# A change to a kernel

A Trainium2 kernel in raw Bass. Each change is traced through the code before it is run; then its result is given, and at the end why.

## The inputs

From the reference program:

~~~python
D_MODEL = 1024
BATCH = 1
SEQ = 256
DEPTH = 1
MEM_LEN = 256
ROPE_THETA = 500000.0
EPS = 1e-6
NEG = -1e30
Q_BLOCK = 128
N_BRANCH = 3
BRANCH_WIDTH = 512
A_HEADS = 8
A_HEAD_DIM = 64
A_ROT = A_HEAD_DIM // 4
IDX_HEADS = 8
IDX_DIM = 64
IDX_ROT = IDX_DIM // 4
TOPK_MAX = 256
B_HEADS = 8
B_NOPE = 64
B_ROPE = 32
B_VDIM = 64
B_QK = B_NOPE + B_ROPE
B_Q_RANK = 384
B_KV_RANK = 256
M_HEADS = 4
M_HEAD_DIM = 128
SPLITS = (
    A_HEADS * A_HEAD_DIM,
    A_HEADS * A_HEAD_DIM,
    A_HEADS * A_HEAD_DIM,
    IDX_HEADS * IDX_DIM,
    IDX_DIM,
    IDX_HEADS,
    BRANCH_WIDTH,
    B_Q_RANK,
    B_KV_RANK,
    B_ROPE,
    BRANCH_WIDTH,
    M_HEADS * M_HEAD_DIM,
    BRANCH_WIDTH,
    N_BRANCH * D_MODEL,
)
D_IN = (4 * A_HEADS * A_HEAD_DIM + IDX_DIM + IDX_HEADS + BRANCH_WIDTH
        + B_Q_RANK + B_KV_RANK + B_ROPE + BRANCH_WIDTH
        + M_HEADS * M_HEAD_DIM + BRANCH_WIDTH + N_BRANCH * D_MODEL)
CHUNK = 64
DA_HEADS = 4
DA_QK_DIM = D_MODEL // 16
def setup_inputs(seed=0):
    out = dict(first_inputs(seed))
    for name, value in second_inputs(seed + 1).items():
        if name != "x":
            out[name + "_2"] = value
    return out
def setup_inputs(seed=0):
    import zlib
    import numpy as np
    out = dict(_drawn_inputs(seed))
    spreads = {}
    factors = {'g_qn_a': 4.446,
     'g_kn_a': 7.616,
     'g_cq': 5.809,
     'g_ckv': 5.054,
     'g_qn_b': 5.232,
     'g_kn_b': 5.168,
     'g_mem': 8.0,
     'g_qn_m': 6.777,
     'g_kn_m': 7.871,
     'da_out_norm_2': 2.77,
     'norm_cross_2': 8.0,
     'norm_mem_2': 4.029,
     'cross_q_norm_2': 8.0,
     'cross_k_norm_2': 5.317,
     'b_group_2': 28.64,
     'b_expert_2': 29.377,
     'gla_out_norm_2': 4.15,
     'norm_ffn_2': 8.0}
    for name, (base, spread) in spreads.items():
        noise = np.random.default_rng([zlib.crc32(name.encode()), seed]).standard_normal(out[name].shape)
        drawn = base * np.exp(spread * noise) if base else spread * noise
        out[name] = __import__('jax').numpy.asarray(drawn.astype(out[name].dtype))
    for name, factor in factors.items():
        out[name] = (out[name] * factor).astype(out[name].dtype)
    return out
~~~

## The kernel

This version passes the check below. Parts that the changes do not touch are left out, as marked.

~~~python
import math
from contextlib import ExitStack
import numpy as np
import concourse.bass as bass
from concourse import mybir
F32 = mybir.dt.float32
I32 = mybir.dt.int32
U32 = mybir.dt.uint32
ALU = mybir.AluOpType
ACT = mybir.ActivationFunctionType
AX_X = mybir.AxisListType.X
P = 128
D = 1024
S = 256
TT = S // P
KD = D // P
# ... lines 17 to 34 left out
GC_NORM, GC_MEM, GC_MIX, GC_CROSS, GC_MEM2, GC_FFN, GC_CQ, GC_CKV, GC_GATEB, GC_N = 0, 8, 16, 24, 32, 40, 48, 51, 53, 55
GB_A, GB_B, GB_M, GB_DA, GB_DAO, GB_GLAO, GB_X, GB_ROUTE, GB_LAM, GB_N = 0, 128, 320, 576, 704, 832, 960, 1472, 1508, 1764
def two_block_layer(nc, A, out):
    ctx = ExitStack()
    with ctx:
# ... lines 40 to 45 left out
        X = sb("X", TT * D)
        XT = sb("XT", KD * S)
        R1 = sb("R1", TT * D)
        R2 = sb("R2", KD * S)
# ... lines 50 to 52 left out
        ZT = sb("ZT", 3072)
        SQ = sb("SQ", 2048)
# ... lines 55 to 62 left out
        before = sb("before", P)
# ... lines 64 to 69 left out
        GB = sb("GB", GB_N)
# ... lines 71 to 77 left out
        SM, EX = SME[:, 0:1024], SME[:, 1024:2048]
# ... lines 79 to 83 left out
        RS = sb("RS", 32)
        SMALL = sb("SMALL", 80)
# ... lines 86 to 91 left out
        X3, R1v, R3v = v2(X), v2(R1), v2(R3)
        ZTv = v2(ZT)
        XT3, R2T = kt(XT[:, :], KD), kt(R2[:, :], KD)
# ... lines 95 to 164 left out
        rows_squared = sem("rows_squared")
        rows_normed = sem("rows_normed")
        heads_normed = sem("heads_normed")
# ... lines 168 to 277 left out
        def slot_of(name):
            c = chunk_at[name]
            width = chunks[c][1]
            k = SLOT // width
            return slots[c % RING][:, 0:k * width].rearrange("p (k n) -> p k n", k=k)
        acc_no, aux_no, aux_uses, last_job = {}, {}, [0] * 4, {}
        def wait_full(eng, key):
            if key in acc_no:
                n = acc_no[key]
                eng.wait_ge(acc_full[n % 2], n // 2 + 1)
                return ACC[n % 2]
            b, n = aux_no[key]
            eng.wait_ge(aux_full[b], n + 1)
            return AUX[b]
        def wait_drained(eng, key):
            if key in acc_no:
                n = acc_no[key]
                eng.wait_ge(acc_free[n % 2], n // 2 + 1)
            else:
                b, n = aux_no[key]
                eng.wait_ge(aux_free[b], n + 1)
        def free_sem(key):
            return acc_free[acc_no[key] % 2] if key in acc_no else aux_free[aux_no[key][0]]
# ... lines 301 to 308 left out
        first_unit, n_units = {}, 0
# ... lines 310 to 358 left out
        def _(pe):
            def acc(key):
                n = len(acc_no)
                acc_no[key] = n
                if n >= 2:
                    pe.wait_ge(acc_free[n % 2], n // 2)
                return ACC[n % 2], acc_full[n % 2]
            def aux(b, key):
                n = aux_uses[b]
                aux_uses[b] += 1
                aux_no[key] = (b, n)
                if n:
                    pe.wait_ge(aux_free[b], n)
                return AUX[b], aux_full[b]
            def wait_chunk(name):
                c = chunk_at[name]
                pe.wait_ge(slot_landed[c % RING], landed_value[c])
            def project(name, lhs, k=KD, a=0, width=512, key=None, between=None):
                wait_chunk(name)
                bank, full = acc(key or name)
                w = slot_of(name)
                for t in range(TT):
                    if t and between:
                        between()
                    for i in range(k):
                        mm = nc.tensor.matmul(bank[:, t * 512:t * 512 + width], lhs[:, i, t * P:(t + 1) * P],
                                              w[:, i, a:a + width], start=(i == 0), stop=(i == k - 1))
                mm.then_inc(full, 1)
                last_job[name] = key or name
            def project_t(name, rhs, tiles=4, m=P, between=None):
                wait_chunk(name)
                bank, full = acc(name)
                w = slot_of(name)
                for j in range(tiles):
                    if j == 2 and between:
                        between()
                    for i in range(KD):
                        mm = nc.tensor.matmul(bank[0:m, j * S:(j + 1) * S], w[:, i, j * P:j * P + m],
# ... lines 397 to 414 stand in the diff
                score, value, dims = branches[name]
                U = len(units[name])
                for s in range(a, U + 3 if b is None else b):
                    if s < U:
                        u = first_unit[name] + s
                        t, h = units[name][s]
                        nk = keys_of(t)
                        bank, full = aux(SB0 + u % 2, ("S", u))
                        for i in range(2):
                            mm = score(bank[:, i * nk:(i + 1) * nk], t, h, i, nk)
                        mm.then_inc(full, 1)
                    if 2 <= s < U + 2:
                        u = first_unit[name] + s - 2
                        t, h = units[name][s - 2]
                        nk = keys_of(t)
                        pe.wait_ge(normed, u + 1)
                        bank, full = aux(TB, ("T", u))
                        e = blocks(u, nk)
                        heads = 1 if name == "DA" else 2
                        for j in range(nk // P):
                            for i in range(heads):
                                mm = nc.tensor.transpose(bank[:, (j * heads + i) * P:(j * heads + i + 1) * P],
                                                         e[:, i, j * P:(j + 1) * P], ident[:, :])
                        mm.then_inc(full, 1)
                    if s >= 3:
                        u = first_unit[name] + s - 3
                        t, h = units[name][s - 3]
                        nk = keys_of(t)
                        wait_drained(pe, ("T", u))
                        bank, full = aux(OB, ("O", u))
                        p = buf(PT, u)
                        for d in range(dims):
                            for j in range(nk // P):
                                first, last = j == 0, j == nk // P - 1
                                if name == "DA":
                                    mm = nc.tensor.matmul(bank[:, 0:P], p[:, j * P:(j + 1) * P], value(j, h, d),
                                                          start=first, stop=last)
                                else:
                                    mm = nc.tensor.matmul(bank[:, d * 256:(d + 1) * 256], value(j, h, d),
                                                          p[:, j * 256:(j + 1) * 256], start=first, stop=last)
                        mm.then_inc(full, 1)
# ... lines 456 to 475 left out
            bank, full = aux(3, "gains")
            nc.tensor.transpose(bank[:, 0:GC_N], GR[:, :], ident[0:GC_N, 0:GC_N]).then_inc(full, 1)
# ... lines 478 to 505 left out
            for n in range(8):
                t, h = n // 4, n % 4
                nk = keys_of(t)
                bank, full = aux(n % 4, ("dots", n))
# ... lines 510 to 512 left out
                mm.then_inc(full, 1)
# ... lines 514 to 543 left out
            def end_b():
                attend("B", 8)
                pe.wait_ge(heads_normed, 5)
# ... lines 547 to 557 left out
            wait_drained(pe, ("O", first_unit["A"] + 7))
# ... lines 559 to 562 left out
            for n in (1, 2):
                project(f"gate{n}0", XT3)
                project(f"gate{n}1", XT3)
                wait_drained(pe, ("O", first_unit["ABM"[n]] + len(units["ABM"[n]]) - 1))
# ... lines 567 to 583 left out
            bank, full = acc("gate_z")
# ... lines 585 to 587 left out
            mm.then_inc(full, 1)
# ... lines 589 to 592 left out
            pe.wait_ge(heads_normed, 6)
# ... lines 594 to 598 left out
            for t in range(TT):
                bank, full = acc(("intra", t))
# ... lines 601 to 606 left out
                mm.then_inc(full, 1)
            bank, full = aux(3, "kend")
# ... lines 609 to 612 left out
            mm.then_inc(full, 1)
# ... lines 614 to 616 left out
            for c in range(3):
                bank, full = aux(c, ("state", c))
# ... lines 619 to 621 left out
                mm.then_inc(full, 1)
            project("dv", XT3)
            wait_drained(pe, ("intra", 1))
            wait_drained(pe, ("state", 2))
            for t in range(TT):
                bank, full = aux(3, ("gla", t))
                for h in range(4):
                    o = bank[:, h * P:(h + 1) * P]
                    nc.tensor.matmul(o, ATT[:, t, h, :], GV[:, t, h * P:(h + 1) * P], start=True, stop=False,
                                     skip_group_check=True)
                    for c in range(2):
                        if 2 * t + c:
                            mm = nc.tensor.matmul(bank[64 * c:64 * c + 64, h * P:(h + 1) * P],
                                                  QLZ[:, h, t * P + 64 * c:t * P + 64 * c + 64],
                                                  ST[:, 2 * t + c - 1, h // 2, :], start=False, stop=(c == 1),
                                                  skip_group_check=True)
                mm.then_inc(full, 1)
# ... lines 639 to 642 left out
            attend("DA", 0, 2)
            project("ckv2", R2T)
            attend("DA", 2, 8)
            def end_da():
                attend("DA", 8)
                pe.wait_ge(mix_ready, 1)
                for t in range(TT):
                    turn(2 * t + 1, ("mix", t, 1))
            project("ckv3", R2T, between=end_da)
            pe.wait_ge(heads_normed, 8)
# ... lines 653 to 694 stand in the diff
            mm.then_inc(full, 1)
            pe.wait_ge(route_ready, 1)
            bank, full = aux(1, "ranks")
            nc.tensor.matmul(bank[:, 0:32], before[:, :], R_sel[:, 0, :], start=True, stop=True)
            nc.tensor.matmul(bank[:, 32:64], before[:, :], R_sel[:, 1, :], start=True, stop=False)
# ... lines 700 to 707 stand in the diff
                                          start=True, stop=False, skip_group_check=True)
            mm.then_inc(moe_picks_turned, 1)
            def gather():
                for h in range(2):
                    for t in range(TT):
                        mm = nc.tensor.matmul(AUX[h][:, :], M_pick[:, t, :], ZTv[:, t, h * 512:(h + 1) * 512],
                                              start=(t == 0), stop=(t == TT - 1))
                mm.then_inc(moe_gathered, 1)
            def turn_input():
                for j in range(KD):
# ... lines 718 to 721 left out
            wait_drained(pe, "router")
# ... lines 723 to 726 left out
            with pe.Fori(0, PAIRS) as i:
# ... lines 728 to 730 left out
                for k in range(KD):
                    for e in range(2):
                        mm = nc.tensor.matmul(AUX[2][64 * e:64 * e + 64, :], M_xt[:, k, 64 * e:64 * e + 64],
                                              m_slot[e][:, k, :], start=(k == 0), stop=(k == KD - 1))
# ... lines 735 to 737 left out
                for k in range(KD):
                    for e in range(2):
                        mm = nc.tensor.matmul(AUX[3][64 * e:64 * e + 64, :], M_xt[:, k, 64 * e:64 * e + 64],
                                              m_slot[2 + e][:, k, :], start=(k == 0), stop=(k == KD - 1))
# ... lines 742 to 764 left out
                for t in range(TT):
                    for h in range(2):
                        mm = nc.tensor.matmul(ACC[t][:, h * 512:(h + 1) * 512], M_place[:, t * P:(t + 1) * P],
                                              M_o[:, h * 512:(h + 1) * 512], start=False, stop=False,
                                              skip_group_check=True)
# ... lines 770 to 772 left out
            with pe.If(fullest > CAP):
                pe.wait_ge(moe_input, PAIRS + 1)
                with pe.Fori(0, N_EXPERTS) as e:
                    for s in range(3):
                        pe.wait_ge(all_landed[s], e * 16 + 16)
                    for t in range(TT):
# ... lines 779 to 790 left out
                        for k in range(4):
                            for h in range(2):
                                mm = nc.tensor.matmul(ACC[t][:, h * 512:(h + 1) * 512], M_hidt[:, k, :],
                                                      g_down[:, k, h * 512:(h + 1) * 512], start=False, stop=False,
                                                      skip_group_check=True)
# ... lines 796 to 802 left out
        def _(sp):
            sp.dma_start(R1v, rows(A["mem"])).then_inc(mem_landed, 16)
            for dst, src in gains:
                sp.dma_start(dst, src).then_inc(gains_landed, 16)
            sp.dma_start(X3, rows(A["x"])).then_inc(x_landed, 16)
            for c, (name, width, parts) in enumerate(chunks):
                if c >= RING:
                    wait_full(sp, last_job[chunks[c - RING][0]])
                for first, src in parts:
                    k, n = src.shape[1], src.shape[2]
                    dst = slot_of(name)[:, 0:k, first:first + n]
                    sp.dma_start(dst, src).then_inc(slot_landed[c % RING], 16)
                if c == RING - 1:
                    for dst, src in small:
                        sp.dma_start(dst, src, allow_slow_non_contiguous=dst.dtype == I32).then_inc(small_landed, 16)
# ... lines 818 to 828 left out
            for name, a, b in (("w_group_2", 0, 4), ("w_expert_2", 4, 36)):
                sp.dma_start(kt(WR, KD)[:, :, a:b], A[name][0].rearrange("(k p) n -> p k n", p=P)).then_inc(router_landed, 16)
            for s in (4, 5):
                sp.dma_start(dsts[s], WD[s - 4].rearrange("(k p) n -> p k n", p=P)).then_inc(moe_landed[s], 16)
            for s in order:
                c = max(c for c in range(len(chunks)) if c % RING == s)
                wait_full(sp, last_job[chunks[c][0]])
                w = (WG, WG, WU, WU)[s]
                sp.dma_start(dsts[s], w[s % 2].rearrange("(k p) n -> p k n", p=P)).then_inc(moe_landed[s], 16)
            with sp.Fori(0, PAIRS - 1) as i:
                for group, used in enumerate((moe_gate, moe_up, moe_down)):
                    src = [expert_parts(2 * group + j, i * 2 + (2 + j)) for j in range(2)]
                    sp.wait_ge(used, i + 1)
                    for j in range(2):
                        sp.dma_start(dsts[2 * group + j], src[j]).then_inc(moe_landed[2 * group + j], 16)
            sp.wait_ge(flag_ready, 1)
            fullest = sp.value_load(FLAG[0:1, 0:1])
            with sp.If(fullest > CAP):
                sp.wait_ge(moe_down, PAIRS)
                for w, dst, landed in ((WG, m_slot[0], 0), (WU, m_slot[1], 1), (WD, g_down, 2)):
                    sp.dma_start(dst, w[0].rearrange("(k p) n -> p k n", p=P)).then_inc(all_landed[landed], 16)
# ... lines 850 to 861 left out
        def _(pool):
            steps = [0]
            def link(ins):
                steps[0] += 1
                ins.then_inc(pool_steps, 1)
                pool.wait_ge(pool_steps, steps[0])
# ... lines 868 to 892 left out
            g.tensor_scalar(pref[:, 8:12], iota[:, 0:4], -1.0, 4.0, ALU.mult, ALU.add).then_inc(consts_ready, 1)
# ... lines 894 to 922 left out
            pool.wait_ge(heads_normed, 3)
# ... lines 924 to 926 left out
            g.memset(SMALL[:, 72:73], 0.0).then_inc(roped, 1)
            pool.wait_ge(heads_normed, 4)
            for t in range(TT):
                rope(heads(PJ3, t, PJ_QA, 16, 64), t, 0, 8, 2, 16)
            g.memset(SMALL[:, 73:74], 0.0).then_inc(roped, 1)
            for k in range(2):
                wait_full(pool, ("O", first_unit["M"] + 2 + k))
# ... lines 934 to 942 left out
            g.tensor_tensor(QP, kt(GQ, 2), kt(EP, 2), ALU.mult)
            g.tensor_tensor(QN, kt(GQ, 2), kt(EN, 2), ALU.mult)
            g.tensor_tensor(KE, kt(GK, 2), kt(EE, 2), ALU.mult).then_inc(gla_products, 1)
        @block.scalar
        def _(act):
            a_ = nc.scalar
            steps = [0]
            def link(ins):
# ... lines 951 to 960 stand in the diff
            sq_calls = [0]
            def square_heads(src, dst, w):
                if sq_calls[0]:
                    act.wait_ge(squares_used, sq_calls[0])
                sq_calls[0] += 1
                a_.activation(dst, src, ACT.Square, scale=w ** -0.5).then_inc(squares_ready, 1)
            def drain(key, pairs):
                bank = wait_full(act, key)
                for dst, src in pairs:
                    last = a_.activation(dst, src(bank), ACT.Copy)
                last.then_inc(free_sem(key), 1)
            def by_token(T3, c, width=512):
                return [(T3[:, t, c:c + width], lambda b, t=t: b[:, t * 512:t * 512 + width]) for t in range(TT)]
            def drain_turned(key, dst, n, rows_=P):
                t = key[1]
                drain(key, [(dst[0:rows_, :, t * P:(t + 1) * P],
                             lambda b: b[0:rows_, 0:n * P].rearrange("p (k q) -> p k q", k=n))])
            def drain_padded(key, dst):
                t = key[1]
                view = dst.rearrange("p (h i) q -> p h i q", i=2)
                drain(key, [(view[64 * i:64 * i + 64, :, i, t * P:(t + 1) * P],
                             lambda b, i=i: b[64 * i:64 * i + 64, :].rearrange("p (k q) -> p k q", k=4)) for i in range(2)])
            def soften(name, a=0, b=None):
                U = len(units[name])
                for s in range(a, U + 2 if b is None else b):
                    if s < U:
                        u = first_unit[name] + s
# ... lines 988 to 994 left out
                    if s >= 2:
                        u = first_unit[name] + s - 2
                        nk = keys_of(units[name][s - 2][0])
                        n = nk if name == "DA" else 2 * nk
                        bank = wait_full(act, ("T", u))
                        if u >= 2:
                            wait_full(act, ("O", u - 2))
                        a_.activation(buf(PT, u)[:, 0:n], bank[:, 0:n], ACT.Copy).then_inc(free_sem(("T", u)), 1)
            act.wait_ge(consts_ready, 1)
            square_rows(0, R1v, R3v, [(mem_landed, 16)])
            act.wait_ge(rows_normed, 1)
# ... lines 1006 to 1008 left out
            drain("mk", by_token(R1v, 0))
            wait_drained(act, "mk")
            square_heads(R1v[:, :, 0:512], SQ[:, 0:1024].rearrange("p (t n) -> p t n", t=TT), 128)
            drain("mv", by_token(R1v, 512))
            drain("cq", by_token(PJ3, PJ_CQ, 384))
            drain("small", by_token(PJ3, PJ_KI, 360))
            wait_drained(act, "cq")
            wait_drained(act, "small")
            act.wait_ge(rows_normed, 4)
            for t in range(TT):
                for j, (c, w) in enumerate(((PJ_CQ, 384), (PJ_CKV, 256))):
                    junk = ((SM[:, 0:384], SM[:, 384:640]), (SM[:, 640:1024], EX[:, 768:1024]))[t][j]
                    last = a_.activation(junk, PJ3[:, t, c:c + w], ACT.Square, scale=w ** -0.5,
                                         accum_out=SMALL[:, 68 + 2 * t + j:69 + 2 * t + j])
            last.then_inc(rows_squared, 1)
            drain("qi", by_token(PJ3, PJ_QI))
            drain("uq0", by_token(QB, 0))
            drain("uq1", by_token(QB, 512, 256))
            wait_drained(act, "uq1")
            square_heads(QB, SQ[:, 0:1536].rearrange("p (t n) -> p t n", t=TT), 96)
            for g in range(2):
                drain(f"ukv{g}", [(T[:, t, 4 * g:4 * g + 4, :],
# ... lines 1031 to 1033 left out
            for t in range(TT):
                drain_padded(("qi", t), QPAD)
                drain(("ki", t), [(KIT[:, t * P:(t + 1) * P], lambda b: b[:, 0:P])])
            act.wait_ge(kb_joined, 1)
            square_heads(R2[:, 0:1536], SQ[:, 0:1536], 96)
            drain("qa", by_token(PJ3, PJ_QA))
            for n in range(8):
# ... lines 1041 to 1044 left out
                a_.activation(buf(SM, n)[:, 0:2 * nk], bank[:, 0:2 * nk], ACT.Relu).then_inc(free_sem(("dots", n)), 1)
            drain("ka", by_token(PJ3, PJ_KA))
# ... lines 1047 to 1049 left out
            drain("va", by_token(PJ3, PJ_VA))
            def tanh_of(key, dst, cols_=lambda b: b[:, :], done=None):
                bank = wait_full(act, key)
                a_.activation(dst, cols_(bank), ACT.Tanh, scale=0.5).then_inc(done or tanh_ready, 1)
# ... lines 1054 to 1060 left out
            drain("qm", by_token(PJ3, PJ_QM))
# ... lines 1062 to 1074 left out
            tanh_of("gate00", TH[0], by_half, free_sem("gate00"))
            soften("M", 0, 2)
            wait_drained(act, ("O", first_unit["M"] - 1))
            tanh_of("gate01", TH[1], by_half, free_sem("gate01"))
            soften("M", 2)
            for n in (1, 2):
                for h in range(2):
                    wait_drained(act, f"wb{n - 1}{h}")
                    tanh_of(f"gate{n}{h}", TH[h], by_half, free_sem(f"gate{n}{h}"))
            wait_drained(act, "wb21")
            act.wait_ge(rows_squared, 3)
            square_rows(2, R1v, R3v, [(mem2_landed, 16)])
            act.wait_ge(rows_normed, 6)
            square_rows(3, X3, ZTv, ["wout0", "wout1"])
            drain("ckv0", by_token(R1v, 0))
            drain("gr", [(GRT[:, :], lambda b: b[0:16, 0:S])])
            bank = wait_full(act, "gqk")
            a_.activation(GQ, bank[:, 0:512], ACT.Copy, scale=64 ** -0.5)
            a_.activation(GK, bank[:, 512:1024], ACT.Copy).then_inc(free_sem("gqk"), 1)
# ... lines 1094 to 1097 left out
            last.then_inc(free_sem("gate_z"), 1)
# ... lines 1099 to 1102 left out
            drain("dq", by_token(DQ, 0))
            drain("dk", by_token(DK, 0))
# ... lines 1105 to 1111 left out
            square_heads(PJ[:, 0:2048], SQ[:, :], 64)
            drain("gv", by_token(GV, 0))
            drain("ckv1", by_token(R1v, 512))
# ... lines 1115 to 1119 left out
            a_.activation(SMALL[:, 50:52], SMALL[:, 48:50], ACT.Exp).then_inc(lambda_exp, 1)
            tanh_of("gg", GG, by_half)
            drain("dv", by_token(DV, 0))
            act.wait_ge(heads_normed, 6)
            for t in range(TT):
                drain(("gla", t), [(OG[:, t, :], lambda b: b[:, :])])
            wait_drained(act, ("gla", 1))
            square_heads(OG, SQ[:, 0:1024].rearrange("p (t n) -> p t n", t=TT), 128)
# ... lines 1128 to 1130 left out
            drain("ckv2", by_token(R3v, 0))
            soften("DA", 2)
            for k in range(2):
                wait_drained(act, ("O", first_unit["C"] - 1 - k))
            square_heads(MIXA, SQ[:, 0:1024].rearrange("p (t n) -> p t n", t=TT), 128)
            for h in (1, 0):
                for t in range(TT):
                    drain_turned(("mix", t, h), XT3[:, 4 * h:4 * h + 4, :], 4)
            drain("ckv3", by_token(R3v, 512))
            square_heads(R1[:, :], SQ[:, :], 256)
# ... lines 1141 to 1158 stand in the diff
            for h in range(2):
                last = a_.activation(M_rows[:, h * 512:(h + 1) * 512], AUX[h][:, :], ACT.Copy)
            last.then_inc(moe_rows, 1)
            with act.Fori(0, PAIRS) as i:
                act.wait_ge(moe_gate, i + 1)
                a_.activation(M_th, AUX[2][:, :], ACT.Tanh, scale=0.5).then_inc(moe_tanh, 1)
                act.wait_ge(moe_gathered, i + 2)
                for h in range(2):
                    last = a_.activation(M_rows[:, h * 512:(h + 1) * 512], AUX[h][:, :], ACT.Copy)
# ... lines 1168 to 1183 left out
        def _(dve):
            v = nc.vector
            steps = [0]
            def link(ins):
                steps[0] += 1
                ins.then_inc(dve_steps, 1)
                dve.wait_ge(dve_steps, steps[0])
            def rsqrt(n, src):
                x, y, a, b = (NW[:, i * 32:i * 32 + n] for i in range(4))
                link(v.tensor_scalar(x, src, EPS, None, ALU.add))
                link(v.tensor_scalar(NWI[:, 0:n], x.bitcast(I32), 1, None, ALU.logical_shift_right))
                link(v.tensor_scalar(y.bitcast(I32), NWI[:, 0:n], -1.0, RSQRT_SEED, ALU.mult, ALU.add))
                for k in range(3):
                    link(v.tensor_tensor(a, y, y, ALU.mult))
                    link(v.scalar_tensor_tensor(out=b, in0=a, scalar=-0.5, in1=x, op0=ALU.mult, op1=ALU.mult))
                    dst = RS[:, 0:n] if k == 2 else y
                    link(v.scalar_tensor_tensor(out=dst, in0=b, scalar=1.5, in1=y, op0=ALU.add, op1=ALU.mult))
            def norm_rows(n, src, dst, squared):
                dve.wait_ge(rows_squared, squared)
# ... lines 1203 to 1210 stand in the diff
                        v.tensor_tensor(dst[:, 4 * h:4 * h + 4, t * P:(t + 1) * P],
                                        bank[:, :].rearrange("p (k q) -> p k q", k=4),
                                        GC[:, gain + 4 * h:gain + 4 * h + 4].unsqueeze(2).broadcast_to([P, 4, P]),
                                        ALU.mult).then_inc(free_sem(key), 1)
            sq_calls = [0]
            def norm_heads(squares, groups, w, apply, n_gains):
                sq_calls[0] += 1
                dve.wait_ge(squares_ready, sq_calls[0])
                v.tensor_reduce(MS[:, 0:groups], squares.rearrange("p (g w) -> p g w", g=groups), AX_X,
                                ALU.add).then_inc(squares_used, 1)
                dve.wait_ge(squares_used, sq_calls[0])
                rsqrt(groups, MS[:, 0:groups])
                apply()
            def scale_heads(view, c0, h):
                w = view.shape[2]
                return v.tensor_tensor(view, view, RS[:, c0:c0 + h].unsqueeze(2).broadcast_to([P, h, w]), ALU.mult)
            def gain_heads(view, c, factor=None):
                h, w = view.shape[1], view.shape[2]
                gb = GB[:, c:c + w].unsqueeze(1).broadcast_to([P, h, w])
                if factor is None:
                    return v.tensor_tensor(view, view, gb, ALU.mult)
                return v.scalar_tensor_tensor(out=view, in0=view, scalar=factor, in1=gb, op0=ALU.mult, op1=ALU.mult)
            def hv(ap, h):
                return ap.rearrange("p (h w) -> p h w", h=h)
            def mask_scores(name, u, t, h):
                nk = keys_of(t)
                bank = wait_full(dve, ("S", u))
                if u >= 4:
                    wait_full(dve, ("T", u - 4))
# ... lines 1240 to 1245 left out
                else:
                    ins = v.scalar_tensor_tensor(out=m, in0=b, scalar=scales[name],
                                                 in1=mask.unsqueeze(1).broadcast_to([P, 2, nk]), op0=ALU.mult, op1=ALU.add)
                ins.then_inc(free_sem(("S", u)), 1)
                wait_drained(dve, ("S", u))
                v.tensor_reduce(stat(u, 0), m, AX_X, ALU.max, negate=True).then_inc(masked, 1)
            def normalize(name, u, t, h):
# ... lines 1253 to 1256 left out
                if name == "DA":
                    link(v.tensor_scalar(e[:, 0, :], e[:, 0, :], stat(u, 2)[:, 0:1], None, ALU.mult))
                    link(v.tensor_scalar(stat(u, 2)[:, 1:2], stat(u, 2)[:, 1:2], SMALL[:, 54:55], None, ALU.mult))
                    v.scalar_tensor_tensor(out=e[:, 0, :], in0=e[:, 1, :], scalar=stat(u, 2)[:, 1:2], in1=e[:, 0, :],
                                           op0=ALU.mult, op1=ALU.add).then_inc(normed, 1)
                else:
                    v.tensor_tensor(e, e, stat(u, 2).unsqueeze(2).broadcast_to([P, 2, nk]), ALU.mult).then_inc(normed, 1)
            def take_output(name, u, t, h):
                bank = wait_full(dve, ("O", u))
                free = free_sem(("O", u))
# ... lines 1267 to 1285 left out
            def silu_t(key, dst):
# ... lines 1287 to 1289 left out
                v.scalar_tensor_tensor(out=dst, in0=dst, scalar=1.0, in1=bank[:, :], op0=ALU.add,
                                       op1=ALU.mult).then_inc(free_sem(key), 1)
            dve.wait_ge(consts_ready, 1)
            bank = wait_full(dve, "gains")
            v.tensor_copy(GC[:, :], bank[:, 0:GC_N]).then_inc(free_sem("gains"), 1)
# ... lines 1295 to 1297 left out
            drain_rows("mem", R2T, GC_MEM)
            drain_rows("x0", XT3, GC_NORM)
# ... lines 1300 to 1316 left out
            def apply_km():
# ... lines 1318 to 1322 left out
                ins.then_inc(heads_normed, 1)
            norm_heads(SQ[:, 0:1024], 8, 128, apply_km, 1)
            dve.wait_ge(rows_squared, 3)
# ... lines 1326 to 1331 left out
            for t in range(TT):
                for name, n, dst, gain in (("cq", 3, CQT, GC_CQ), ("ckv", 2, CKVT, GC_CKV)):
                    bank = wait_full(dve, (name, t))
                    v.tensor_tensor(dst[:, :, t * P:(t + 1) * P], bank[:, 0:n * P].rearrange("p (k q) -> p k q", k=n),
                                    GC[:, gain:gain + n].unsqueeze(2).broadcast_to([P, n, P]),
                                    ALU.mult).then_inc(free_sem((name, t)), 1)
            link(v.tensor_scalar(WI, PJ3[:, :, PJ_WI:PJ_WI + 8], 64 ** -0.5 * 8 ** -0.5, None, ALU.mult))
            def apply_heads(per_tile, gain, count=True):
# ... lines 1340 to 1346 left out
                ins.then_inc(heads_normed, 1)
# ... lines 1348 to 1386 left out
            def apply_a(q, k, g0):
                def go():
# ... lines 1389 to 1401 left out
                    ins.then_inc(heads_normed, 1)
# ... lines 1403 to 1414 left out
            for n in range(3):
                for h in range(2):
                    dst = R1v[:, :, h * 512:(h + 1) * 512]
# ... lines 1418 to 1423 left out
                    ins.then_inc(free_sem(key), 1)
# ... lines 1425 to 1432 left out
            for t in range(TT):
                for h in range(2):
                    key = ("merged", t, h)
                    bank = wait_full(dve, key)
                    v.tensor_copy(XT3[:, 4 * h:4 * h + 4, t * P:(t + 1) * P],
                                  bank[:, :].rearrange("p (k q) -> p k q", k=4)).then_inc(free_sem(key), 1)
            def add_to_x(key, h, factor):
                bank = wait_full(dve, key)
                x = X3[:, :, h * 512:(h + 1) * 512]
                v.scalar_tensor_tensor(out=x, in0=bank[:, :].rearrange("p (t n) -> p t n", t=TT), scalar=factor, in1=x,
                                       op0=ALU.mult, op1=ALU.add).then_inc(free_sem(key), 1)
                wait_drained(dve, key)
            norm_rows(2, R1v, R3v, 4)
            add_to_x("wout0", 0, 0.25)
            drain_rows("mem2", R2T, GC_MEM2)
            add_to_x("wout1", 1, 0.25)
            norm_rows(3, X3, ZTv, 5)
            drain_rows("x1", XT3, GC_MIX)
            lam = GB[:, GB_LAM:GB_LAM + 256].rearrange("p (a b d) -> p a b d", a=2, b=2)
            link(v.tensor_tensor(lam[:, :, 0, :], lam[:, :, 0, :], lam[:, :, 1, :], ALU.mult))
            v.tensor_reduce(SMALL[:, 48:50], lam[:, :, 0, :], AX_X, ALU.add).then_inc(lambda_dots, 1)
# ... lines 1454 to 1474 left out
            for t in range(TT):
# ... lines 1476 to 1478 left out
                v.copy_predicated(ATT[:, t, :, :], future[:, :].bitcast(U32).unsqueeze(1).broadcast_to([P, 4, P]),
                                  pb[:, 1]).then_inc(free_sem(("intra", t)), 1)
# ... lines 1481 to 1483 left out
            v.tensor_copy(KEN[64:128, 1, :, :], kb_[64:128]).then_inc(free_sem("kend"), 1)
            dve.wait_ge(tanh_ready, 4)
            bank = wait_full(dve, "gg")
            v.scalar_tensor_tensor(out=GG, in0=GG, scalar=1.0, in1=bank[:, :].rearrange("p (t n) -> p t n", t=TT),
                                   op0=ALU.add, op1=ALU.mult).then_inc(free_sem("gg"), 1)
            for c in range(3):
                bank = wait_full(dve, ("state", c))
                for h in range(2):
                    for i in range(2):
# ... lines 1493 to 1496 left out
                        else:
                            ins = v.scalar_tensor_tensor(out=ST[r, c, h, :], in0=ST[r, c - 1, h, :],
                                                         scalar=DEC[r, 4 * h + c:4 * h + c + 1], in1=u_, op0=ALU.mult, op1=ALU.add)
                ins.then_inc(free_sem(("state", c)), 1)
                wait_drained(dve, ("state", c))
            dve.wait_ge(lambda_exp, 1)
            link(v.tensor_tensor(SMALL[:, 53:54], SMALL[:, 51:52], SMALL[:, 50:51], ALU.subtract))
            link(v.tensor_scalar(SMALL[:, 54:55], SMALL[:, 53:54], -LAM_INIT, None, ALU.add))
            def apply_out(view, gain, factor):
                def go():
                    for t in range(TT):
                        ins = scale_heads(hv(view[:, t, :], 4), 4 * t, 4)
                    link(ins)
                    for t in range(TT):
                        ins = gain_heads(hv(view[:, t, :], 4), gain, factor)
                    ins.then_inc(heads_normed, 1)
                return go
            attention("DA", 0, 2)
            norm_heads(SQ[:, 0:1024], 8, 128, apply_out(OG, GB_GLAO, 0.5), 1)
            dve.wait_ge(heads_normed, 7)
            v.tensor_tensor(GG, GG, OG, ALU.mult).then_inc(mix_ready, 1)
            attention("DA", 2)
# ... lines 1519 to 1538 stand in the diff
                            GB[:, GB_ROUTE:GB_ROUTE + 36].unsqueeze(1).broadcast_to([P, TT, 36]),
                            ALU.add).then_inc(free_sem("router"), 1)
            wait_drained(dve, "router")
            lg, le = R_log[:, :, 0:4], R_log[:, :, 4:36].rearrange("p t (g j) -> p t g j", g=4)
            def first_best(x, n, m, w, one, pr):
                link(v.tensor_reduce(m, x, AX_X, ALU.max))
                link(v.tensor_tensor(w, x, b4(m, n), ALU.is_equal))
                link(v.tensor_tensor(w, w, pr.unsqueeze(1).broadcast_to([P, TT, n]), ALU.mult))
                link(v.tensor_reduce(R_m, w, AX_X, ALU.max))
# ... lines 1548 to 1551 left out
            link(v.tensor_reduce(R_el, R_big.rearrange("p t g j -> p t j g"), AX_X, ALU.add))
            first_best(R_el, 8, R_m1, R_w8, R_s1, pref[:, 0:8])
            link(v.scalar_tensor_tensor(out=R_el, in0=R_s1, scalar=NEG, in1=R_el, op0=ALU.mult, op1=ALU.add))
# ... lines 1555 to 1557 left out
            link(v.tensor_reduce(R_m1, R_exp4, AX_X, ALU.add))
            link(v.scalar_tensor_tensor(out=R_m2, in0=R_exp2, scalar=1.0, in1=R_m1, op0=ALU.add, op1=ALU.mult))
# ... lines 1560 to 1563 left out
            link(v.tensor_tensor(R_w8, R_w8, R_el, ALU.add))
            link(v.tensor_tensor(R_s1, R_s1, R_s2, ALU.add))
            for t in range(TT):
                for dst, src in ((R_gate[:, t, 0:32], R_w8), (R_sel[:, t, :], R_s1)):
                    ins = v.tensor_tensor(hv(dst, 4), R_gs[:, t, :].unsqueeze(2).broadcast_to([P, 4, 8]),
                                          src[:, t, :].unsqueeze(1).broadcast_to([P, 4, 8]), ALU.mult)
# ... lines 1570 to 1580 left out
            v.tensor_tensor(R_over, R_over, R_gate[:, :, 0:32], ALU.mult).then_inc(free_sem("ranks"), 1)
# ... lines 1582 to 1655 left out
~~~

## The check

Each version is built for the chip and then run in the instruction-level simulator with its race detector on. The run must end, and the outputs must be finite and agree with the reference within bounds. A version can fail by a data race, a semaphore race, a deadlock, NaN or inf, wrong values, a read of memory that it has not written, or a refusal by the build. The simulator fills memory that was never written with NaN and refuses most reads of bytes that still belong to an earlier tile.

## Change 1, to the kernel above

~~~diff
--- before.py
+++ after.py
@@ -397,18 +397,31 @@
                                               rhs[:, i, :], start=(i == 0), stop=(i == KD - 1))
                 mm.then_inc(full, 1)
                 last_job[name] = name
+            def project_rows(names, lhs, key, before=lambda t, h: None):
+                for t in range(TT):
+                    bank, full = acc((key, t))
+                    for h in range(2):
+                        before(t, h)
+                        wait_chunk(names[h])
+                        w = slot_of(names[h])
+                        for i in range(KD):
+                            mm = nc.tensor.matmul(bank[:, h * 512:(h + 1) * 512], lhs[:, i, t * P:(t + 1) * P],
+                                                  w[:, i, :], start=(i == 0), stop=(i == KD - 1))
+                    mm.then_inc(full, 1)
+                for name in names:
+                    last_job[name] = (key, TT - 1)
             def turn(b, key):
                 bank, full = aux(b, key)
                 for j, src in enumerate(jobs[key]):
                     mm = nc.tensor.transpose(bank[0:src.shape[1], j * P:(j + 1) * P], src, ident[:, :])
                 mm.then_inc(full, 1)
-            def turn_rows(name, n):
-                for t in range(TT):
+            def turn_rows(name, n, tiles=range(TT), spread=2):
+                for t in tiles:
                     pe.wait_ge(rows_normed, 2 * n + t + 1)
                     for g in range(2):
-                        turn(2 * t + g, (name, t, g))
-            def wait_turned(name):
-                for t in range(TT):
+                        turn(spread * t + g, (name, t, g))
+            def wait_turned(name, tiles=range(TT)):
+                for t in tiles:
                     for g in range(2):
                         wait_drained(pe, (name, t, g))
             def attend(name, a=0, b=None):
@@ -653,42 +666,57 @@
             for t in range(TT):
                 turn(2 * t, ("mix", t, 0))
             wait_turned("mix")
-            for h in range(2):
-                project(f"wo{h}", XT3)
-            pe.wait_ge(heads_normed, 9)
-            for t in range(TT):
-                for g in range(2):
-                    turn(2 * t + g, ("xk", t, g))
-            turn_rows("x2", 4)
-            wait_turned("x2")
-            for h in range(2):
-                project(f"wcq{h}", XT3)
-            pe.wait_ge(heads_normed, 10)
-            for t in range(TT):
+            def during_wo(t, h):
+                if (t, h) == (1, 0):
+                    pe.wait_ge(heads_normed, 9)
+                    for t in range(TT):
+                        for g in range(2):
+                            turn(2 * t + g, ("xk", t, g))
+                elif (t, h) == (1, 1):
+                    turn_rows("x2", 4, [0])
+            project_rows(("wo0", "wo1"), XT3, "wo", during_wo)
+            wait_turned("x2", [0])
+            def during_wcq(t, h):
+                if (t, h) == (0, 1):
+                    turn_rows("x2", 4, [1])
+                elif (t, h) == (1, 0):
+                    wait_turned("x2", [1])
+                elif (t, h) == (1, 1):
+                    turn_queries(0)
+            def turn_queries(t):
+                pe.wait_ge(heads_normed, 10 + t)
                 for g in range(2):
                     turn(2 * t + g, ("xq", t, g))
+            project_rows(("wcq0", "wcq1"), XT3, "wcq", during_wcq)
+            turn_queries(1)
             wait_turned("xq")
             wait_turned("xk")
             attend("C", 0, 4)
-            bank, full = acc("wco0")
-            wait_chunk("wco0")
-            w = slot_of("wco0")
-            for h in range(4):
-                attend("C", 4 + h, 5 + h) if h < 3 else None
-                wait_drained(pe, ("O", first_unit["C"] + h))
-                for i in (2 * h, 2 * h + 1):
-                    for t in range(TT):
-                        mm = nc.tensor.matmul(bank[:, t * 512:(t + 1) * 512], XT3[:, i, t * P:(t + 1) * P], w[:, i, :],
-                                              start=(i == 0), stop=(i == KD - 1), skip_group_check=True)
-            mm.then_inc(full, 1)
-            last_job["wco0"] = "wco0"
-            project("wco1", XT3)
-            turn_rows("x3", 5)
-            wait_turned("x3")
+            for t in range(TT):
+                bank, full = acc(("wco", t))
+                for head in range(4):
+                    if t == 0:
+                        if head < 3:
+                            attend("C", 4 + head, 5 + head)
+                        wait_drained(pe, ("O", first_unit["C"] + head))
+                    elif head == 2:
+                        turn_rows("x3", 5, [0])
+                    for h in range(2):
+                        wait_chunk(f"wco{h}")
+                        for i in (2 * head, 2 * head + 1):
+                            mm = nc.tensor.matmul(bank[:, h * 512:(h + 1) * 512], XT3[:, i, t * P:(t + 1) * P],
+                                                  slot_of(f"wco{h}")[:, i, :], start=(i == 0), stop=(i == KD - 1),
+                                                  skip_group_check=True)
+                mm.then_inc(full, 1)
+            for h in range(2):
+                last_job[f"wco{h}"] = ("wco", 1)
             pe.wait_ge(router_landed, 32)
-            bank, full = aux(0, "router")
+            bank, full = aux(2, "router")
             WR3 = WR[:, :].rearrange("p (k n) -> p k n", k=KD)
             for t in range(TT):
+                if t:
+                    turn_rows("x3", 5, [1], spread=0)
+                wait_turned("x3", [t])
                 for i in range(KD):
                     mm = nc.tensor.matmul(bank[:, 36 * t:36 * t + 36], XT3[:, i, t * P:(t + 1) * P], WR3[:, i, :],
                                           start=(i == 0), stop=(i == KD - 1))
@@ -700,8 +728,8 @@
             nc.tensor.matmul(bank[:, 32:64], ones[:, :], R_sel[:, 0, :], start=False, stop=True)
             nc.tensor.matmul(bank[:, 64:96], ones[:, :], R_sel[:, 0, :], start=True, stop=False)
             nc.tensor.matmul(bank[:, 64:96], ones[:, :], R_sel[:, 1, :], start=False, stop=True).then_inc(full, 1)
-            wait_drained(pe, "wco0")
-            wait_drained(pe, "wco1")
+            for t in range(TT):
+                wait_drained(pe, ("wco", t))
             for t in range(TT):
                 for h in range(2):
                     mm = nc.tensor.matmul(ACC[t][:, h * 512:(h + 1) * 512], ident[:, :], X3[:, t, h * 512:(h + 1) * 512],
@@ -951,10 +979,10 @@
                 steps[0] += 1
                 ins.then_inc(act_steps, 1)
                 act.wait_ge(act_steps, steps[0])
-            def square_rows(n, src, junk, ready):
+            def square_rows(n, src, junk, ready, tiles=range(TT)):
                 for r in ready:
-                    wait_drained(act, r) if isinstance(r, str) else act.wait_ge(*r)
-                for t in range(TT):
+                    wait_drained(act, r) if r in acc_no else act.wait_ge(*r)
+                for t in tiles:
                     last = a_.activation(junk[:, t, :], src[:, t, :], ACT.Square, scale=D ** -0.5,
                                          accum_out=SMALL[:, 64 + t:65 + t])
                 last.then_inc(rows_squared, 1)
@@ -1141,18 +1169,18 @@
             for t in range(TT):
                 for h in range(2):
                     drain_turned(("xk", t, h), CK8[:, 4 * h:4 * h + 4, :], 4)
-            square_rows(4, X3, ZTv, ["wo0", "wo1"])
+            for t in range(TT):
+                square_rows(4, X3, ZTv, [("wo", t)], [t])
             CQN = v2(R2)
-            drain("wcq0", by_token(CQN, 0))
-            drain("wcq1", by_token(CQN, 512))
-            wait_drained(act, "wcq0")
-            wait_drained(act, "wcq1")
-            square_heads(R2[:, :], SQ[:, :], 256)
-            for t in range(TT):
+            for t in range(TT):
+                drain(("wcq", t), [(CQN[:, t, :], lambda b: b[:, :])])
+                wait_drained(act, ("wcq", t))
+                square_heads(CQN[:, t, :], SQ[:, t * D:(t + 1) * D], 256)
                 for h in range(2):
                     drain_turned(("xq", t, h), CQ8[:, 4 * h:4 * h + 4, :], 4)
             soften("C")
-            square_rows(5, X3, ZTv, ["wco0", "wco1"])
+            for t in range(TT):
+                square_rows(5, X3, ZTv, [("wco", t)], [t])
             act.wait_ge(route_exp, 1)
             a_.activation(R_exp, R_dif, ACT.Exp).then_inc(route_exp, 1)
             act.wait_ge(moe_gathered, 1)
@@ -1203,8 +1231,12 @@
                 rsqrt(2, SMALL[:, 64:66])
                 for t in range(TT):
                     v.tensor_scalar(dst[:, t, :], src[:, t, :], RS[:, t:t + 1], None, ALU.mult).then_inc(rows_normed, 1)
-            def drain_rows(name, dst, gain):
-                for t in range(TT):
+            def norm_tile(t, src, dst, squared):
+                dve.wait_ge(rows_squared, squared)
+                rsqrt(1, SMALL[:, 64 + t:65 + t])
+                v.tensor_scalar(dst[:, t, :], src[:, t, :], RS[:, 0:1], None, ALU.mult).then_inc(rows_normed, 1)
+            def drain_rows(name, dst, gain, tiles=range(TT)):
+                for t in tiles:
                     for h in range(2):
                         key = (name, t, h)
                         bank = wait_full(dve, key)
@@ -1519,20 +1551,28 @@
             norm_heads(SQ[:, 0:1024], 8, 128, apply_out(MIXA, GB_DAO, 1.0 - LAM_INIT), 1)
             def apply_cross(T, gain):
                 def go():
-                    link(scale_heads(hv(T[:, :], 8), 0, 8))
-                    gain_heads(hv(T[:, :], 8), gain).then_inc(heads_normed, 1)
+                    for h in range(T.shape[1] // 256):
+                        head = T[:, 256 * h:256 * h + 256]
+                        ins = v.scalar_tensor_tensor(out=head, in0=head, scalar=RS[:, h:h + 1], in1=GB[:, gain:gain + 256],
+                                                     op0=ALU.mult, op1=ALU.mult)
+                    ins.then_inc(heads_normed, 1)
                 return go
-            norm_heads(SQ[:, :], 8, 256, apply_cross(R1, GB_X + 256), 1)
-            add_to_x("wo0", 0, 1.0)
-            add_to_x("wo1", 1, 1.0)
-            norm_rows(4, X3, ZTv, 6)
-            drain_rows("x2", XT3, GC_CROSS)
-            norm_heads(SQ[:, :], 8, 256, apply_cross(R2, GB_X), 1)
+            norm_heads(SQ[:, :], 8, 256, apply_cross(R1[:, :], GB_X + 256), 1)
+            def add_tile(key, t):
+                bank = wait_full(dve, (key, t))
+                v.tensor_tensor(X3[:, t, :], bank[:, :], X3[:, t, :], ALU.add).then_inc(free_sem((key, t)), 1)
+                wait_drained(dve, (key, t))
+            for t in range(TT):
+                add_tile("wo", t)
+                norm_tile(t, X3, ZTv, 6 + t)
+                drain_rows("x2", XT3, GC_CROSS, [t])
+            for t in range(TT):
+                norm_heads(SQ[:, t * D:(t + 1) * D], 4, 256, apply_cross(R2[:, t * D:(t + 1) * D], GB_X), 1)
             attention("C")
-            add_to_x("wco0", 0, 1.0)
-            add_to_x("wco1", 1, 1.0)
-            norm_rows(5, X3, ZTv, 7)
-            drain_rows("x3", XT3, GC_FFN)
+            for t in range(TT):
+                add_tile("wco", t)
+                norm_tile(t, X3, ZTv, 8 + t)
+                drain_rows("x3", XT3, GC_FFN, [t])
             b4 = lambda ap, n: ap.unsqueeze(2).broadcast_to([P, TT, n])
             bank = wait_full(dve, "router")
             v.tensor_tensor(R_log, bank[:, 0:72].rearrange("p (t n) -> p t n", t=TT),
~~~

### Trace

1. The diff, in order.
 - PE gains `project_rows`: one ACC pair per token tile, key `(key, t)`. `turn_rows` gains `tiles` and `spread`, `wait_turned` gains `tiles`.
 - The PE body for wo, xk, x2, wcq, xq, wco, x3 and router is reordered. The router moves from AUX 0 to AUX 2.
 - The last PE waits become `("wco", t)`.
 - ACT `square_rows` gains `tiles` and tests `r in acc_no`. The wo, wcq and wco stages run per tile, touching X3, ZTv, R2, SQ and SMALL[64:66].
 - DVE gains `norm_tile`, a tiled `drain_rows`, `add_tile` and a fused `apply_cross`. The cross query norm becomes two calls.

2. rows_squared. Earlier ACT calls bring it to 1, 2, 3 (the cq/ckv squares), 4 and 5. The new calls give 6 and 7 for wo, then 8 and 9 for wco. DVE waits `6 + t` and `8 + t`, so the counts agree. rows_normed is 8 after n=3; the `norm_tile` calls give 9, 10, 11, 12. `turn_rows` waits 2n+t+1, which is 9 and 10 for n=4 and 11 and 12 for n=5. These match.

3. heads_normed. R1 gives 9, R2 tile 0 gives 10, tile 1 gives 11. PE waits 9 for xk and `10 + t` for xq. Square calls on ACT (OG, MIXA, R1, R2 t0, R2 t1) line up with `norm_heads` on DVE, and both counters grow by the same extra call.

4. Does a DVE write of XT hit a running projection? During wo t=1, PE at (1,1) turns x2 tile 0, and `drain_rows("x2", ..., [0])` writes XT3 columns 0:128. The wo matmuls still running read `lhs[:, i, 128:256]`. Those that read 0:128 finished before full of ("wo",0), which DVE waited for in `add_tile`. Tile 1 is written after full of ("wo",1), while wcq t=0 reads 0:128. PE waits `wait_turned("x2", [0])` before wcq t=0 and `[1]` at (1,0). The columns are disjoint or ordered.

5. Same question for wco. Units of C write XT3 and each is awaited at t=0 through `wait_drained(pe, ("O", ...))`. x3 tile 0 is turned at t=1, head 2. Its drain writes 0:128, whose wco readers ended with full of ("wco",0). wco t=1 reads 128:256. x3 tile 1 is drained after ("wco",1). Router t waits `wait_turned("x3", [t])` first. Closed.

6. Cycle check at wo. PE ends ("wo",0), then waits heads_normed 9 and turns xk into AUX 0..3. DVE does the R1 norm, then `add_tile("wo",0)`, then waits rows_squared 6. ACT drains four xk turns, then squares tile 0. PE then waits rows_normed 9 and turns x2 tile 0 into AUX 0,1, which the xk drains freed. DVE drains these before `add_tile("wo",1)`; PE finishes t=1 without needing that add. At wcq (0,1), rows_normed 10 needs ("wo",1), already issued. At (1,1), heads_normed 10 needs ACT's drain of ("wcq",0), full since the end of t=0, and DVE's norm, which follows x2 tile 1's drain. No cycle.

7. Cycle check at wco and router. At head 2 of t=1, rows_normed 11 needs attention C finished on DVE and soften C on ACT. All four O units were already awaited by PE. Router takes AUX 2; x3 tile 1 uses `spread=0`, so AUX 0 and 1, while router's bank stays open and separate. Each router group completes before the next start in that bank, so the cleared bits described in the Trainium skill's "PSUM — Partial Sum Buffer" page do no harm: data stay.

8. ACC order. Each stage still uses two ACC entries, so parity is unchanged. ("wcq",1) waits for ("wo",1) to be drained by DVE, ("wco",0) for ("wcq",0) by ACT. In wco, halves h=0 and h=1 are 512 fp32 each, one 2 KiB bank apiece; the interleaved open groups therefore clear different zero regions. i runs 0..7 with start at 0 and stop at 7 for each half. Both ("wco",t) are drained before the X3 identity matmuls.

9. DMA ring. `last_job` for both names is the tile 1 key, the last reader of both slots. With four slots used by `order`, wcq1 and wco0 reload the wo slots after ("wo",1). The early wait for wco1 at t=0 depends only on already-issued jobs. The chunk list itself is left out. Slot reuse by MoE weights waits on ("wcq",1) or ("wco",1), also final readers.

10. `apply_cross`. R1 has 2048/256 = 8 heads, R2 slices have 4. RS[:, h] is written by a linked step; MS groups are in the same order as the slices. GB_X 960:1216 serves q and 1216:1472 serves k. The STT operands are SBUF with a [P,1] scalar, and each head is visited once, so no read follows an unfinished write. For R2 tile 1 the rsqrt rewrites RS[:,0:4] after tile 0's STT reads. Many linked steps on the DVE queue lie between, and that queue is strict FIFO by the skill's "TensorE: Matmul & The Clock Gate" page. Their semaphores come from later instructions, so the reads have ended.

11. `norm_tile`. SMALL[:,64+t] is written by ACT before the increment. RS[:,0:1] is linked before the `tensor_scalar`. The next RS rewrite comes after `drain_rows`, which needs PE turns gated on rows_normed. ZTv tile t as ACT junk: for wco, its x2 turns were awaited; DVE overwrites it after rows_squared. X3 tile t is re-read only after `wait_drained`. `add_tile` has one PSUM input.

12. R2. ACT writes CQN tile 1 while PE turns xq tile 0. The jobs table is left out; a key carrying t implies tile t sources. R2T's last reader was ckv3, before wo. CQ8 receives tile 0 before the tile 1 squares; its alias is left out, but XT is excluded because unit outputs go there during C.

13. Does `r in acc_no` misroute? Strings and ("wo",t) are PE-registered keys. Semaphore pairs are hashed and fall to `act.wait_ge(*r)`; this needs hashable semaphores, which the printed lines do not show.

14. Weighing. No fault is found in counts, banks or columns. The riskiest access is DVE writing XT3 tile 0 while PE multiplies wo or wco tile 1; disjoint columns plus `wait_full(dve, (key, t))` in `add_tile` close it. Remaining doubt sits in unseen aliases and keys. The forecast is that the version passes.

Verdict before the run: it passes the check (chance of passing: 86 in 100).

### Result

The version passed the check.

## Why change 1 passed

A near version deadlocked:

~~~text
DeadlockException: Deadlock detected!
simulate(): machine quiescent with 36 timeline(s) still parked — deadlock:
  core 0 I-1783: parked on SemWait { wait: SyncWait { sync_type: semaphore, id: 121, ant_name: Some("aux_free2"), wait_mode: sem_ge_imm, wait_value: Some(52), wait_reg: None }, receive_overhead_ns: 29 }
  core 0 I-2831: parked on SemWait { wait: SyncWait { sync_type: semaphore, id: 148, ant_name: Some("route_exp"), wait_mode: sem_ge_imm, wait_value: Some(1), wait_reg: None }, receive_overhead_ns: 8 }
[cut]
~~~

From that version to this one:

~~~diff
--- before.py
+++ after.py
@@ -416,9 +416,9 @@
                     mm = nc.tensor.transpose(bank[0:src.shape[1], j * P:(j + 1) * P], src, ident[:, :])
                 mm.then_inc(full, 1)
-            def turn_rows(name, n, tiles=range(TT)):
+            def turn_rows(name, n, tiles=range(TT), spread=2):
                 for t in tiles:
                     pe.wait_ge(rows_normed, 2 * n + t + 1)
                     for g in range(2):
-                        turn(2 * t + g, (name, t, g))
+                        turn(spread * t + g, (name, t, g))
             def wait_turned(name, tiles=range(TT)):
                 for t in tiles:
@@ -716,5 +716,5 @@
             for t in range(TT):
                 if t:
-                    turn_rows("x3", 5, [1])
+                    turn_rows("x3", 5, [1], spread=0)
                 wait_turned("x3", [t])
                 for i in range(KD):
~~~

The fragile place is the router job. `bank, full = aux(2, "router")` takes AUX 2 before the token loop. Its `full` increment follows both tiles' matmuls, and only then can DVE add the logits and raise `free_sem("router")`. Between the tiles, PE must turn x3 tile 1.

In this version `turn_rows("x3", 5, [1], spread=0)` makes `turn(spread * t + g, ...)` use banks 0 and 1. Their previous users, the x3 tile 0 turns, are released by `drain_rows` on DVE, and `wait_turned("x3", [0])` has already seen that.

The near version had `turn(2 * t + g, ...)`, so with t = 1 the first turn asked for bank 2. `aux` then waits for every earlier use of that bank to be freed, router included. PE would have to pass this wait to finish the router job that frees the bank, so it waits on itself.

The message fits: a wait for `aux_free2` to reach 52, likely PE's, with router as the 52nd use. The wait for `route_exp` at 1 is likely ACT's `act.wait_ge(route_exp, 1)`, downstream of the router logits. The deciding rule is in the code: `if n: pe.wait_ge(aux_free[b], n)` on one in-order PE stream.

On a chip. No chip run of this version is shown, and a pass in the simulator leaves that open.

The trace in hindsight. The forecast was right. Step 7 decided it: "Router takes AUX 2; x3 tile 1 uses `spread=0`, so AUX 0 and 1". It kept the banks apart but did not spell out the self-wait that the other choice creates.

Step 12 is false in "ACT writes CQN tile 1 while PE turns xq tile 0". ACT drains both `("xq", 0, h)` keys, each after a `wait_full`, before it drains `("wcq", 1)`, so tile 0's turns are complete by then.

Steps 9 and 12 rested on left-out lines (ring order, `jobs`, the alias of `CQ8`), and step 13 left `r in acc_no` open. The simulator pass settles these for this check only.

To carry over. When a job holding a PSUM bank is split so that other work runs inside it, compute the bank index of each inner job and check that none asks for the held bank, whose release comes only after the outer job ends.
